# Initialisation of the constant-one and statistics columns on the vector engine

A Trainium2 kernel in raw Bass, reviewed for correctness before it was run.

## The reference

~~~python
import jax, jax.numpy as jnp
from jax import lax
import numpy as np
D_MODEL = 2048
BATCH = 1
SEQ = 256
DEPTH = 1
MEM_LEN = 256
EPS = 1e-6
GN_EPS = 1e-5
ROPE_THETA = 10000.0
HEAD_DIM = 64
ATT_Q_HEADS = 16
ATT_KV_HEADS = 2
ATT_WIDTH = ATT_Q_HEADS * HEAD_DIM
WINDOW = 128
BLOCK = 128
RET_HEADS = 4
RET_HEAD_DIM = 256
RET_WIDTH = RET_HEADS * RET_HEAD_DIM
RET_CHUNK = 128
MIX_WIDTH = ATT_WIDTH + RET_WIDTH
ATT_KV_WIDTH = ATT_KV_HEADS * HEAD_DIM
IN_COLS = ATT_WIDTH + 2 * ATT_KV_WIDTH + 4 * RET_WIDTH
XATT_HEADS = 4
XATT_HEAD_DIM = 128
XATT_WIDTH = XATT_HEADS * XATT_HEAD_DIM
PEER_HEADS = 8
PEER_N_KEYS = 128
PEER_N_EXPERTS = PEER_N_KEYS * PEER_N_KEYS
PEER_QUERY_DIM = 256
PEER_HALF_DIM = PEER_QUERY_DIM // 2
PEER_TOPK = 16
PEER_TOKEN_BLOCK = 128
kernel_name = "hymba_swa_retnet_peer_hybrid"
def rmsnorm(x, g):
    xf = x.astype(jnp.float32)
    y = xf * lax.rsqrt(jnp.mean(xf * xf, axis=-1, keepdims=True) + EPS)
    return (y * g.astype(jnp.float32)).astype(x.dtype)
def rope(x, positions):
    dh = x.shape[-1]
    inv_freq = ROPE_THETA ** (-jnp.arange(0, dh, 2, dtype=jnp.float32) / dh)
    ang = positions.astype(jnp.float32)[..., None] * inv_freq
    cos = jnp.cos(ang)[:, :, None, :]
    sin = jnp.sin(ang)[:, :, None, :]
    xf = x.astype(jnp.float32)
    x1, x2 = xf[..., : dh // 2], xf[..., dh // 2:]
    out = jnp.concatenate([x1 * cos - x2 * sin, x2 * cos + x1 * sin], axis=-1)
    return out.astype(x.dtype)
def sliding_window_attention(q, k, v, sinks):
    B, S = q.shape[0], q.shape[1]
    nb = S // BLOCK
    G = ATT_Q_HEADS // ATT_KV_HEADS
    qb = q.reshape(B, nb, BLOCK, ATT_KV_HEADS, G, HEAD_DIM)
    kb = k.reshape(B, nb, BLOCK, ATT_KV_HEADS, HEAD_DIM)
    vb = v.reshape(B, nb, BLOCK, ATT_KV_HEADS, HEAD_DIM)
    pad = ((0, 0), (1, 0), (0, 0), (0, 0), (0, 0))
    kk = jnp.concatenate([jnp.pad(kb, pad)[:, :-1], kb], axis=2)
    vv = jnp.concatenate([jnp.pad(vb, pad)[:, :-1], vb], axis=2)
    scores = jnp.einsum('bnqhgd,bnkhd->bnhgqk', qb, kk).astype(jnp.float32) * (HEAD_DIM ** -0.5)
    qi = jnp.arange(BLOCK)[:, None] + BLOCK
    ki = jnp.arange(2 * BLOCK)[None, :]
    band = (qi - ki >= 0) & (qi - ki < WINDOW)
    blk = jnp.arange(nb)[:, None, None]
    valid = band[None] & ((blk > 0) | (ki[None] >= BLOCK))
    scores = jnp.where(valid[None, :, None, None], scores, -jnp.inf)
    sink = sinks.astype(jnp.float32).reshape(ATT_KV_HEADS, G)[None, None, :, :, None, None]
    sink = jnp.broadcast_to(sink, scores.shape[:-1] + (1,))
    probs = jax.nn.softmax(jnp.concatenate([scores, sink], axis=-1), axis=-1)[..., :-1]
    out = jnp.einsum('bnhgqk,bnkhd->bnqhgd', probs.astype(v.dtype), vv)
    return out.reshape(B, S, ATT_Q_HEADS, HEAD_DIM)
def retention(q, k, v):
    B, S = q.shape[0], q.shape[1]
    C = RET_CHUNK
    nc = S // C
    qc = q.astype(jnp.float32).reshape(B, nc, C, RET_HEADS, RET_HEAD_DIM)
    kc = k.astype(jnp.float32).reshape(B, nc, C, RET_HEADS, RET_HEAD_DIM) * (RET_HEAD_DIM ** -0.5)
    vc = v.astype(jnp.float32).reshape(B, nc, C, RET_HEADS, RET_HEAD_DIM)
    log_gamma = jnp.log1p(-jnp.exp2(-5.0 - jnp.arange(RET_HEADS, dtype=jnp.float32)))
    idx = jnp.arange(C, dtype=jnp.float32)
    diff = idx[:, None] - idx[None, :]
    decay = jnp.where(diff[None] >= 0, jnp.exp(jnp.maximum(diff, 0.0)[None] * log_gamma[:, None, None]), 0.0)
    inner = jnp.einsum('bnihd,bnjhd->bnhij', qc, kc) * decay[None, None]
    inner_out = jnp.einsum('bnhij,bnjhe->bnihe', inner, vc)
    zeta = jnp.exp((C - 1 - idx)[None, :] * log_gamma[:, None])
    xi = jnp.exp((idx + 1)[None, :] * log_gamma[:, None])
    kv = jnp.einsum('bnjhd,hj,bnjhe->bnhde', kc, zeta, vc)
    chunk_decay = jnp.exp(C * log_gamma)[None, :, None, None]
    def step(state, kv_n):
        return state * chunk_decay + kv_n, state
    init = jnp.zeros((B, RET_HEADS, RET_HEAD_DIM, RET_HEAD_DIM), jnp.float32)
    _, states = lax.scan(step, init, jnp.moveaxis(kv, 1, 0))
    states = jnp.moveaxis(states, 0, 1)
    cross = jnp.einsum('bnihd,hi,bnhde->bnihe', qc, xi, states)
    return (inner_out + cross).reshape(B, S, RET_HEADS, RET_HEAD_DIM)
def hybrid_mixer(xn, positions, w_in, sinks, att_gain, ret_gain, w_out):
    B, S, _ = xn.shape
    dt = xn.dtype
    h = xn @ w_in
    splits = [ATT_WIDTH, ATT_WIDTH + ATT_KV_WIDTH, ATT_WIDTH + 2 * ATT_KV_WIDTH]
    base = ATT_WIDTH + 2 * ATT_KV_WIDTH
    splits += [base + RET_WIDTH, base + 2 * RET_WIDTH, base + 3 * RET_WIDTH]
    qa, ka, va, qr, kr, vr, gr = jnp.split(h, splits, axis=-1)
    qa = rope(qa.reshape(B, S, ATT_Q_HEADS, HEAD_DIM), positions)
    ka = rope(ka.reshape(B, S, ATT_KV_HEADS, HEAD_DIM), positions)
    va = va.reshape(B, S, ATT_KV_HEADS, HEAD_DIM)
    oa = sliding_window_attention(qa, ka, va, sinks).astype(jnp.float32)
    oa = oa * lax.rsqrt(jnp.mean(oa * oa, axis=-1, keepdims=True) + EPS)
    oa = oa.reshape(B, S, ATT_WIDTH) * att_gain.astype(jnp.float32)
    qr = rope(qr.reshape(B, S, RET_HEADS, RET_HEAD_DIM), positions)
    kr = rope(kr.reshape(B, S, RET_HEADS, RET_HEAD_DIM), positions)
    vr = vr.reshape(B, S, RET_HEADS, RET_HEAD_DIM)
    orr = retention(qr, kr, vr)
    mu = jnp.mean(orr, axis=-1, keepdims=True)
    var = jnp.mean(jnp.square(orr - mu), axis=-1, keepdims=True)
    orr = ((orr - mu) * lax.rsqrt(var + GN_EPS)).reshape(B, S, RET_WIDTH) * ret_gain.astype(jnp.float32)
    orr = orr * jax.nn.silu(gr.astype(jnp.float32))
    y = jnp.concatenate([oa, orr], axis=-1).astype(dt)
    return y @ w_out
def memory_cross_attention(xn, memn, w_xq, w_xk, w_xv, w_xo):
    B, S, _ = xn.shape
    M = memn.shape[1]
    q = (xn @ w_xq).reshape(B, S, XATT_HEADS, XATT_HEAD_DIM)
    k = (memn @ w_xk).reshape(B, M, XATT_HEADS, XATT_HEAD_DIM)
    v = (memn @ w_xv).reshape(B, M, XATT_HEADS, XATT_HEAD_DIM)
    s = jnp.einsum('bshd,bmhd->bhsm', q, k).astype(jnp.float32) * (XATT_HEAD_DIM ** -0.5)
    p = jax.nn.softmax(s, axis=-1).astype(v.dtype)
    o = jnp.einsum('bhsm,bmhd->bshd', p, v).reshape(B, S, XATT_WIDTH)
    return o @ w_xo
def peer_ffn(xn, w_pq, sub_keys, expert_u, expert_v):
    B, S, D = xn.shape
    T = B * S
    xt = xn.reshape(T, D)
    q = (xt @ w_pq).reshape(T, PEER_HEADS, 2, PEER_HALF_DIM)
    s = jnp.einsum('thpd,hpkd->thpk', q, sub_keys).astype(jnp.float32)
    s1, i1 = lax.top_k(s[:, :, 0], PEER_TOPK)
    s2, i2 = lax.top_k(s[:, :, 1], PEER_TOPK)
    cand_s = (s1[..., :, None] + s2[..., None, :]).reshape(T, PEER_HEADS, PEER_TOPK * PEER_TOPK)
    cand_i = (i1[..., :, None] * PEER_N_KEYS + i2[..., None, :]).reshape(T, PEER_HEADS, PEER_TOPK * PEER_TOPK)
    top_s, top_pos = lax.top_k(cand_s, PEER_TOPK)
    experts = jnp.take_along_axis(cand_i, top_pos, axis=-1)
    gates = jax.nn.softmax(top_s, axis=-1).astype(xn.dtype)
    nblk = T // PEER_TOKEN_BLOCK
    hk = PEER_HEADS * PEER_TOPK
    def block(args):
        xb, eb, gb = args
        u = jnp.take(expert_u, eb, axis=0)
        act = jax.nn.gelu(jnp.einsum('tkd,td->tk', u, xb), approximate=False)
        v = jnp.take(expert_v, eb, axis=0)
        return jnp.einsum('tk,tkd->td', gb * act, v)
    y = lax.map(block, (xt.reshape(nblk, PEER_TOKEN_BLOCK, D),
                        experts.reshape(nblk, PEER_TOKEN_BLOCK, hk),
                        gates.reshape(nblk, PEER_TOKEN_BLOCK, hk)))
    return y.reshape(B, S, D)
def setup_inputs(seed: int = 0) -> dict:
    key = jax.random.key(seed)
    ks = jax.random.split(key, 24)
    nrm = jax.random.normal
    f32 = jnp.float32
    def gain(k, n):
        return 1.0 + 0.02 * nrm(k, (DEPTH, n), f32)
    x = nrm(ks[0], (BATCH, SEQ, D_MODEL), f32)
    mem = nrm(ks[1], (BATCH, MEM_LEN, D_MODEL), f32)
    offsets = jax.random.randint(ks[2], (BATCH, 1), 0, 4096, dtype=jnp.int32)
    positions = offsets + jnp.arange(SEQ, dtype=jnp.int32)[None, :]
    return {
        "x": x,
        "mem": mem,
        "positions": positions,
        "mix_norm_gain": gain(ks[3], D_MODEL),
        "w_in": nrm(ks[4], (DEPTH, D_MODEL, IN_COLS), f32) * D_MODEL ** -0.5,
        "att_sinks": nrm(ks[5], (DEPTH, ATT_Q_HEADS), f32),
        "att_out_gain": gain(ks[6], ATT_WIDTH),
        "ret_out_gain": gain(ks[7], RET_WIDTH),
        "w_out": nrm(ks[8], (DEPTH, MIX_WIDTH, D_MODEL), f32) * MIX_WIDTH ** -0.5,
        "cross_norm_gain": gain(ks[9], D_MODEL),
        "mem_norm_gain": gain(ks[10], D_MODEL),
        "w_xq": nrm(ks[11], (DEPTH, D_MODEL, XATT_WIDTH), f32) * D_MODEL ** -0.5,
        "w_xk": nrm(ks[12], (DEPTH, D_MODEL, XATT_WIDTH), f32) * D_MODEL ** -0.5,
        "w_xv": nrm(ks[13], (DEPTH, D_MODEL, XATT_WIDTH), f32) * D_MODEL ** -0.5,
        "w_xo": nrm(ks[14], (DEPTH, XATT_WIDTH, D_MODEL), f32) * XATT_WIDTH ** -0.5,
        "ffn_norm_gain": gain(ks[15], D_MODEL),
        "w_peer_q": nrm(ks[16], (DEPTH, D_MODEL, PEER_HEADS * PEER_QUERY_DIM), f32) * D_MODEL ** -0.5,
        "peer_sub_keys": nrm(ks[17], (DEPTH, PEER_HEADS, 2, PEER_N_KEYS, PEER_HALF_DIM), f32) * PEER_HALF_DIM ** -0.5,
        "peer_u": nrm(ks[18], (DEPTH, PEER_N_EXPERTS, D_MODEL), f32) * D_MODEL ** -0.5,
        "peer_v": nrm(ks[19], (DEPTH, PEER_N_EXPERTS, D_MODEL), f32) * (PEER_HEADS * PEER_TOPK) ** -0.5,
        "final_norm_gain": 1.0 + 0.02 * nrm(ks[20], (D_MODEL,), f32),
    }
def reference(x, mem, positions, mix_norm_gain, w_in, att_sinks, att_out_gain, ret_out_gain, w_out,
              cross_norm_gain, mem_norm_gain, w_xq, w_xk, w_xv, w_xo, ffn_norm_gain,
              w_peer_q, peer_sub_keys, peer_u, peer_v, final_norm_gain):
    for l in range(DEPTH):
        x = x + hybrid_mixer(rmsnorm(x, mix_norm_gain[l]), positions, w_in[l], att_sinks[l],
                             att_out_gain[l], ret_out_gain[l], w_out[l])
        x = x + memory_cross_attention(rmsnorm(x, cross_norm_gain[l]), rmsnorm(mem, mem_norm_gain[l]),
                                       w_xq[l], w_xk[l], w_xv[l], w_xo[l])
        x = x + peer_ffn(rmsnorm(x, ffn_norm_gain[l]), w_peer_q[l], peer_sub_keys[l], peer_u[l], peer_v[l])
    return rmsnorm(x, final_norm_gain)
_drawn_inputs = setup_inputs
def setup_inputs(seed=0):
    import zlib
    import numpy as np
    out = dict(_drawn_inputs(seed))
    spreads = {}
    factors = {'att_sinks': 8.0,
     'att_out_gain': 4.74,
     'ret_out_gain': 8.0,
     'cross_norm_gain': 8.0,
     'mem_norm_gain': 8.0,
     'ffn_norm_gain': 52.975,
     'final_norm_gain': 8.286}
    for name, (base, spread) in spreads.items():
        noise = np.random.default_rng([zlib.crc32(name.encode()), seed]).standard_normal(out[name].shape)
        drawn = base * np.exp(spread * noise) if base else spread * noise
        out[name] = __import__('jax').numpy.asarray(drawn.astype(out[name].dtype))
    for name, factor in factors.items():
        out[name] = (out[name] * factor).astype(out[name].dtype)
    return out
~~~

## The kernel before

This version passed the check below.

Parts that the change does not touch are left out, as marked.

~~~python
from contextlib import ExitStack
import concourse.bass as bass
from concourse import mybir
F32 = mybir.dt.float32
F32R = mybir.dt.float32r
BF16 = mybir.dt.bfloat16
I32 = mybir.dt.int32
U32 = mybir.dt.uint32
ALU = mybir.AluOpType
ACT = mybir.ActivationFunctionType
AX = mybir.AxisListType.X
P = 128
T = 256
TB = T // P
D = 2048
DC = D // P
EPS = 1e-6
GN_EPS = 1e-5
HD, QH, KVH = 64, 16, 2
RH, RD = 4, 256
XH, XD = 4, 128
PH, NK, TOPK = 8, 128, 16
HP = 2 * PH
QA, KA, VA = 0, 1024, 1152
QR, KR, VR, GR = 1280, 2304, 3328, 4352
IN_COLS = 5376
PW = 1024
RAW, FIRST_LOADS = 6, 4
SPL, GPL = 3, 4
BODY = 12
X_CHUNKS = [slice(0, 2), slice(2, 4), slice(4, 8), slice(8, 12), slice(12, 16)]
IN_TILES = [(0, 512), (512, 512), (1024, 256)] + [(QR + 512 * n, 512) for n in range(8)]
W_IN = 0
W_XK = W_IN + DC * IN_COLS // PW
W_OUT = W_XK + 8
W_XQ = W_OUT + 32
W_XV = W_XQ + 8
W_XO = W_XV + 8
W_PQ = W_XO + 8
FRONT = W_PQ + 32
U0 = FRONT
V0 = U0 + 2 * NK
END = V0 + 2 * NK
assert FRONT % BODY == 0
N_IN = 9
N_XK = N_IN + 1
N_OUT = N_XK + 4
N_XQ = N_OUT + 1
N_XV = N_XQ + 1
N_XO = N_XV + 4
N_PQ = N_XO + 4
A_X, A_MEM, A_Y, A_X1, A_MEM2, A_O, A_X2, A_NORMED = 0, 8, 16, 24, 32, 40, 44, 52
T_Y, T_X1, T_X2 = 0, 8, 16
CHUNKS_PER_BODY = BODY // 2
C_TABLES, C_GATE = 48, 54
C_ONES = C_GATE - 2
GROUPS = 3
TS = P // GROUPS
TD = T - TS
PER = -(-P // GROUPS)
TOK_PAIRS = TD // 2
RING = 3
ACT_BANKS = 3
FOLD_BODY = 10
OPENING, SPARE_BLOCKS, VECTOR_LOW = 8, 5, 8
LAST_BODY = 2 * NK // BODY - 1
RESIDUAL = (FOLD_BODY * BODY + 2, LAST_BODY * BODY + 6)
GAINED_AT, ROWS_FROM, WEIGHTS_AT_PIECE, ROWS_UNTIL = 8, 9, 127, 240
ADDED_AT = (*range(244, 242 + 2 * GROUPS, 2), 251)
# ... lines 70 to 75 left out
PAIRS_PER_BODY = 10
assert CHUNKS_PER_BODY % ACT_BANKS == 0 and V0 % 2 == 0 and U0 % BODY == 0
U_BODIES = 2 * NK // BODY
REST = 2 * NK - U_BODIES * BODY
BIG = NK * T
H_AT = 0
XT_AT = 4096
ANG_AT = 8192
Y_AT = TB * IN_COLS
GN_AT = Y_AT + TB * D
QAT_AT = GN_AT + D
KT_AT = QAT_AT + 8 * T
P_AT = KT_AT + 2 * T
PT_AT = P_AT + 1088
KX_AT = P_AT + 2048
VX_AT = KX_AT + 1024
CS_AT = VX_AT + 1024
DEC_AT = CS_AT + 2 * TB * 160
MASK_AT = DEC_AT + 512
ZETA_AT = MASK_AT + 256
INV_AT = ZETA_AT + 8
XI_AT, QXI_AT = VX_AT, VX_AT + 512
QRT_AT = INV_AT + 160
KRT_AT = QRT_AT + RH * 512
IT_AT = KRT_AT + 2 * 512
ST_AT = IT_AT + RH * 256
KZ_AT = ST_AT + 2 * 512
SMALL_AT = KZ_AT + 2 * 256
IDENT_AT = BIG - P
IOTA_AT = IDENT_AT - P
GAIN_AT = IOTA_AT - 6 * DC
ONES_AT = SMALL_AT + 64
DIAG_AT = ONES_AT + P
RB_AT = DIAG_AT + T
BN_AT = RB_AT + T
assert BN_AT + 64 <= GAIN_AT
MEMT_AT = QAT_AT
MEM_AT = QRT_AT
assert MEMT_AT + DC * T <= KX_AT
X1_AT, QXT_AT, TMP_AT = 0, 8192, 4096
ZH_AT = Y_AT + 48
ZL_AT = ZH_AT + DC * T
XR_AT = QRT_AT
PX_AT, PXT_AT = 4096, 6144
HEAD_BANK = (0, 1, 2, 7)
NORM_STEPS = 4
QPT_AT = 19456
C_FREE = QPT_AT // TD
SK_AT = QPT_AT + HP * T
S_AT = SK_AT + HP * P
assert ZL_AT + DC * T <= QPT_AT and ZH_AT >= QXT_AT + XH * T and TMP_AT + DC * T <= ZH_AT
TK_AT = S_AT + TB * HP * P
SEL_AT = NK * TD
PICK_AT = SEL_AT + GROUPS * P
IDX_AT = PICK_AT + 3 * PER + 1
SUMS_AT = IDX_AT + PER
XG_AT = -(-(SUMS_AT + 2 * PER) // 64) * 64
LATE_AT = XG_AT + D
assert SK_AT <= SEL_AT and SUMS_AT + 2 * PER <= TK_AT and LATE_AT + ACT_BANKS * TD <= GAIN_AT
SS, VAR, ROOT, R = 0, 10, 20, 30
N_X, N_MEM, N_X1, N_X2, N_LAST = 0, 2, 4, 6, 8
A_SS, A_VAR, A_ROOT, A_R = 40, 72, 104, 136
R_VAR, R_ROOT, R_R = 168, 176, 184
MX, RV, UNREAD = 192, 216, 9
CM, NM, SM, CR, SC = 40, 48, 56, 64, 72
LAST_SS = 76
SPARSE_R, ONE = 19, 29
TOP = 80
# ... lines 144 to 146 left out
PI = 3.14159250
def hymba_layer(nc, x, mem, x_t, mem_t, pos, gain_cols, gain_rows, w_front, w_u, w_v, sub_keys, sinks,
                ident_d, iota_d, mask_d, decay_d, zeta_d, xi_d, inv_d, u_rows, v_rows, sparse_d, x2_dram, x2t_dram, out, out_rows):
    ctx = ExitStack()
    with ctx:
        def sb(name, shape, dt=F32):
            return ctx.enter_context(nc.sbuf_tensor(name, shape, dt))
        def sem(name):
            return ctx.enter_context(nc.semaphore(name))
        in_big = ExitStack()
        in_big.enter_context(nc.sbuf_tensor("below_z", [P, ZH_AT], F32))
        zh = in_big.enter_context(nc.sbuf_tensor("zh", [P, DC, T], F32R))
        zl = in_big.enter_context(nc.sbuf_tensor("zl", [P, DC, T], F32R))
# ... lines 160 to 167 left out
        i2_table = of_u.enter_context(nc.sbuf_tensor("i2_table", [P, T], F32))
        hot2_rows = of_u.enter_context(nc.sbuf_tensor("hot2_rows", [P, 2, 2, 2, P], F32R))
        of_u.enter_context(nc.sbuf_tensor("hot_skew", [P, 16], F32))
        hot1_row = of_u.enter_context(nc.sbuf_tensor("hot1_row", [P, 2, P], F32R))
# ... lines 172 to 174 left out
        x_parts = first.enter_context(nc.sbuf_tensor("x_parts", [P, 2, DC, T], F32R))
# ... lines 176 to 179 left out
        ps = ctx.enter_context(nc.psum_tensor("ps", [P, 8, 512], F32))
# ... lines 181 to 197 left out
        H = at(H_AT, TB, IN_COLS)
        Y = at(Y_AT, TB, D)
        QAT = at(QAT_AT, 8, T)
        KT = at(KT_AT, KVH, T)
        PR = at(P_AT, 1088)
        PT = at(PT_AT, 8, P)
        KX = at(KX_AT, XH, T)
        VX = at(VX_AT, TB, XH * XD)
        CS = at(CS_AT, 2, TB, 160)
        DEC = at(DEC_AT, RH, P)
        MASK = at(MASK_AT, 2, P)
        ZETA = at(ZETA_AT, RH)
        XI = at(XI_AT, RH, P)
        QXI = at(QXI_AT, 2, 2, P)
        INV = at(INV_AT, 160)
        QRT = at(QRT_AT, RH, 2, T)
        KRT = at(KRT_AT, 2, 2, T)
        IT = at(IT_AT, RH, TB, P)
        ST = at(ST_AT, 2, 2, RD)
        KZ = at(KZ_AT, 2, RD)
        SINK = at(SMALL_AT, QH)
        POSI = at(SMALL_AT + 16, TB).bitcast(I32)
        POSF = at(SMALL_AT + 18, TB)
        NEG_SINK = at(SMALL_AT + 24, QH)
        ANG = at(ANG_AT, 3, TB * 160)
        TURN = at(ANG_AT + 1280, 2, TB * 160).bitcast(I32)
        XT = at(XT_AT, DC, T)
        XT_SQ, X_SUM = at(Y_AT, DC, T), at(QAT_AT, T)
        MEMT = at(MEMT_AT, DC, T)
        GAIN = at(GAIN_AT, 6, DC)
        ONES = at(ONES_AT, P)
        DIAG = at(DIAG_AT, TB, P)
        RB = at(RB_AT, T)
        BN = at(BN_AT, TB * RH, 6)
        MV = at(BN_AT + 48, TB * RH, 2)
        TMP = at(TMP_AT, DC, T)
        X1 = at(X1_AT, TB, D)
        XR = at(XR_AT, TB, D)
        QXT = at(QXT_AT, XH, T)
        WARM = at(QRT_AT, 512)
        PX = at(PX_AT, XH * TB, T)
        PXT = at(PXT_AT, XH, TB, T)
        QPT = at(QPT_AT, HP, T)
        SK = at(SK_AT, HP, NK)
        S = at(S_AT, TB * PH, 2 * NK)
        W = at(0, NK, TD)
        SEL = at(SEL_AT, GROUPS, P)
        PICK = at(PICK_AT, 3 * PER + 1)
        PICK_GATE, PICK_R = at(PICK_AT + 2 * PER, PER), at(PICK_AT + 3 * PER, 1)
        IDX, SUMS, WEIGHTS = (at(IDX_AT + k * PER, PER) for k in range(3))
        X_GAINED = at(XG_AT, D)
        X_S = x2_back[:, 0]
        ROW = [x2_back[:, 1], gather_low[:, 0], gather_low[:, 1]]
        X2_BACK = [x2_back[:, h, 0:8 * TD].rearrange("p (a b) -> p a b", a=8) for h in range(2)]
        FIRST = X2_BACK[0]
        LATE = at(LATE_AT, ACT_BANKS, TD)
        SUM_SQ, ONE_SQ = (at(LATE_AT + k * TD, TD) for k in range(2))
        Y_S, ADDEND = X_GAINED[0:TS], [ROW[1 + k % 2][0:TS] for k in range(GROUPS + 1)]
        SQ, OUT = at(0, DC, TD), at(DC * TD, DC, TD)
        SECOND = at(2 * DC * TD, 8, TD)
        LAST_VAR, LAST_ROOT, LAST_R = (at(10240 + k * TD, TD) for k in range(3))
        LAST_T, LAST_R_PS = ps[:, 1, 0:TD], ps[:, 2, 0:TD]
        LAST_ONES = at(12288, P)
# ... lines 261 to 440 left out
        def _(act):
# ... lines 442 to 590 left out
                    do[what](k)
                if j == 4:
                    act.wait_ge(x2_out, 16)
                if j % 2 == 1 and j >= 5:
                    gelu(0, j // 2 - 2)
            def body(i):
                for j in range(BODY):
                    high(j, i, U0)
                    if j % 2 == 1:
                        gelu(i * CHUNKS_PER_BODY - ACT_BANKS, j // 2 - 2 + ACT_BANKS)
            with act.Fori(1, C_TABLES // CHUNKS_PER_BODY - 1) as i:
                body(i)
            act.wait_ge(top_ready, 1)
            act.dma_start(SEL, sparse_d.rearrange("p (a b) -> p a b", a=GROUPS)).then_inc(sparse_in, 16)
            GE = at(TK_AT, TB * PH, TOPK)
            nc.scalar.activation(GE, GE, ACT.Exp).then_inc(top_exp, 1)
            body(C_TABLES // CHUNKS_PER_BODY - 1)
            with act.Fori(C_TABLES // CHUNKS_PER_BODY, C_GATE // CHUNKS_PER_BODY) as i:
                body(i)
            with act.Fori(C_GATE // CHUNKS_PER_BODY, NK // CHUNKS_PER_BODY) as i:
                for j in range(BODY):
                    high(j, i, U0)
                    if j % 2 == 1:
                        gelu_in_place(i * CHUNKS_PER_BODY - ACT_BANKS, j // 2 - 2 + ACT_BANKS)
            for j in range(NK // CHUNKS_PER_BODY * BODY, 2 * NK):
                high(j, 0, U0)
                if j % 2 == 1:
                    gelu_in_place(0, j // 2 - 2)
            def high_v(i, j):
                high(j, i, V0)
            def gated_high(k0, j):
                nc.scalar.activation(gate_parts[:, j % GPL, 0, :], W[:, k0 + j, :], ACT.Copy).then_inc(ghi_done, 1)
            high_v(0, 0)
            gelu_in_place(0, NK - 2)
            act.wait_ge(gated, TOK_PAIRS)
            gated_high(0, 0)
            gated_high(0, 1)
            high_v(0, 1)
            act.wait_ge(used, V0)
            gelu_in_place(0, NK - 1)
            high_v(0, 2)
            gated_high(0, 2)
            gated_high(0, 3)
            def load_addend(k):
                source = x2_dram if k == GROUPS - 1 else X_GAINED[(k + 1) * TS:(k + 2) * TS, :]
                act.dma_start(ADDEND[k], source).then_inc(group_in[k], 16)
            def load_back(h):
                act.dma_start(X2_BACK[h], x2t_dram[:, 8 * h:8 * h + 8, :]).then_inc(x2_in, 16)
            for j in range(3, BODY):
                high_v(0, j)
                if j == 4:
                    act.wait_ge(act_taken, NK)
                if j == 3:
                    for g in range(GROUPS):
                        act.dma_start(X_S[g * TS:(g + 1) * TS, :], x2_dram).then_inc(x_s_in, 16)
                    act.dma_start(X_GAINED, gain_rows[0].partition_broadcast(P)).then_inc(gain_s_in, 16)
                gated_high(0, j + 1)
            with act.Fori(1, FOLD_BODY - 1) as i:
                for j in range(BODY):
                    high_v(i, j)
                    gated_high(i * BODY, j + 1)
            for j in range(BODY):
                high_v(FOLD_BODY - 1, j)
                gated_high((FOLD_BODY - 1) * BODY, j + 1)
                if j == 6:
                    load_back(0)
            for j in range(BODY):
                high_v(FOLD_BODY, j)
                gated_high((FOLD_BODY * BODY + j + 1) % NK - (j + 1), j + 1)
                if j == 5:
                    act.wait_ge(rows_taken, PER)
                    nc.scalar.activation(WEIGHTS, SUMS, ACT.Gelu, scale=PICK_R).then_inc(sparse_gelu, 1)
            with act.Fori(FOLD_BODY + 1, LAST_BODY - 1) as i:
                for j in range(BODY):
                    high_v(i, j)
                    gated_high(i * BODY - NK, j + 1)
            for j in range(BODY):
                high_v(LAST_BODY - 1, j)
                gated_high((LAST_BODY - 1) * BODY - NK, j + 1)
            for j in range(BODY):
                high_v(LAST_BODY, j)
                gated_high(LAST_BODY * BODY - NK, j + 1)
                if j == 0:
                    load_back(1)
                if j == 1:
                    act.wait_ge(rows_taken, 2 * PER)
                    load_addend(0)
                    load_addend(1)
                if j == 6:
                    for k in range(2, GROUPS):
                        act.wait_ge(group_added, k - 1)
                        load_addend(k)
                if j == 8:
                    act.wait_ge(group_added, GROUPS - 1)
                    act.dma_start(ADDEND[GROUPS], gain_rows[1].partition_broadcast(TS)).then_inc(last_gain_s_in, 16)
            for j in range(2 * NK // BODY * BODY, 2 * NK):
                high_v(0, j)
                if j + 1 < 2 * NK:
                    gated_high(-NK, j + 1)
                for c in range((j % 4) * 2, (j % 4) * 2 + 2):
                    act.wait_ge(first_squared, c + 1)
                    nc.scalar.activation(FIRST[:, c, :], FIRST[:, c, :], ACT.Copy, scale=GAIN[:, 5, c:c + 1]).then_inc(first_gained, 1)
            root(10, VAR + N_LAST, ROOT + N_LAST, 1)
            nc.scalar.activation(stats[:, UNREAD:UNREAD + 1], stats[:, VAR + N_LAST:VAR + N_LAST + 1], ACT.Abs_reciprocal_sqrt)
            act.wait_ge(glo_done, NK)
            for c in range(8):
                act.wait_ge(second_joined, c + 1)
                nc.scalar.activation(SQ[:, c, :], SECOND[:, c, :], ACT.Square).then_inc(sq_act, 1)
            act.wait_ge(var_ready, 11)
            nc.scalar.activation(LAST_ROOT, LAST_VAR, ACT.Abs_reciprocal_sqrt).then_inc(root_ready, 1)
            for count, m0, m1 in ((1, 0, 2), (2, 2, SPARE_BLOCKS)):
                act.wait_ge(y_first, count)
                act.dma_start(out[:, m0:m1, :], OUT[:, m0:m1, :]).then_inc(out_done, 16)
        @block.vector
        def _(dve):
            n = [0]
            def step(ins):
                n[0] += 1
                ins.then_inc(dve_step, 1)
                dve.wait_ge(dve_step, n[0])
            def inverse_root(count, var, rt, to, cols, ready=None, scratch=None):
                v, t, r = stats[:, var:var + cols], stats[:, rt:rt + cols], stats[:, to:to + cols]
                dve.wait_ge(root_ready, count)
                if scratch is not None:
                    nc.vector.reciprocal(ps[:, scratch, 0:cols], t)
                step(nc.vector.reciprocal(r, t))
                if scratch is not None:
                    t = ps[:, scratch, 0:cols]
                    step(nc.vector.tensor_tensor(t, t, r, ALU.mult))
                    step(nc.vector.tensor_tensor(t, t, v, ALU.mult))
                    step(nc.vector.tensor_scalar(t, t, -0.5, 1.5, ALU.mult, ALU.add))
                    ins = nc.vector.tensor_tensor(r, t, r, ALU.mult)
                    if ready is None:
                        step(ins)
                    else:
                        ins.then_inc(ready, 1)
                    return
                step(nc.vector.tensor_tensor(t, r, r, ALU.mult))
                step(nc.vector.tensor_tensor(t, t, v, ALU.mult))
                step(nc.vector.tensor_scalar(t, t, -0.5, 1.5, ALU.mult, ALU.add))
                ins = nc.vector.tensor_tensor(r, r, t, ALU.mult)
                if ready is None:
                    step(ins)
                else:
                    ins.then_inc(ready, 1)
            def variances(which):
                if which == N_X:
                    dve.wait_ge(x_sums_out, 1)
                    sums = ps[:, 6, 0:TB]
                else:
                    dve.wait_ge(squares, which)
                    sums = stats[:, SS + which:SS + which + 2]
                nc.vector.tensor_scalar(stats[:, VAR + which:VAR + which + 2], sums, 1.0 / D, EPS, ALU.mult, ALU.add).then_inc(var_ready, 1)
            def inverse_rms(count, which, scratch=None):
                inverse_root(count, VAR + which, ROOT + which, R + which, 2, scratch=scratch)
            def split_low(v, b, count=1):
                dve.wait_ge(xh_ready, v + b + 1)
                hi, lo = (zh, zl) if v == A_X2 else (xh, xl)
                for m in (2 * b, 2 * b + 1):
                    ins = nc.vector.scalar_tensor_tensor(lo[:, m, :], act_source(v, m), GAIN[:, gain_of[v], m:m + 1],
                                                         hi[:, m, :], ALU.mult, ALU.subtract)
                ins.then_inc(xl_ready, count)
            def diagonal(which):
                for tb in range(TB):
                    ins = nc.vector.tensor_scalar(DIAG[:, tb, :], ident, stats[:, R + which + tb:R + which + tb + 1], None, ALU.mult)
                ins.then_inc(diag_ready, 1)
            def inverse_by_token(count, bank):
                dve.wait_ge(rb_ready, count)
                nc.vector.tensor_copy(RB, bank).then_inc(rb_out, 1)
                dve.wait_ge(rb_out, count)
            nc.vector.memset(WARM, 0.0).then_inc(warm_ready, 1)
            dve.wait_ge(gain_in, 16)
            split_low(A_X, 0)
            for part, ready, done in ((slice(0, PW // 2), hi_half, lo_half), (slice(PW // 2, PW), hi_done, lo_done)):
                dve.wait_ge(ready, 1)
                nc.vector.tensor_tensor(wlo[:, 0, part], raw[:, 0, part], whi[:, 0, part], ALU.subtract).then_inc(done, 1)
            for b in range(1, VECTOR_LOW):
                split_low(A_X, b)
                dve.wait_ge(hi_done, b + 1)
                nc.vector.tensor_tensor(wlo[:, b % SPL, :], raw[:, b % RAW, :], whi[:, b % SPL, :], ALU.subtract).then_inc(lo_done, 1)
            nc.vector.memset(stats[:, SPARSE_R:ONE + 1], 1.0)
            dve.wait_ge(xt_squared, 4)
            nc.vector.reduce_sum(X_SUM, XT_SQ.rearrange("p m t -> p t m"), AX).then_inc(x_summed, 1)
            dve.wait_ge(angle_in, 2 * 16)
            step(nc.vector.tensor_copy(POSF, POSI))
            for tb in range(TB):
                ins = nc.vector.tensor_scalar(ANG[:, 2, tb * 160:(tb + 1) * 160], INV, POSF[:, tb:tb + 1], None, ALU.mult)
            step(ins)
            turns = ps[:, 4:6, 0:TB * 160]
            for k, shift in ((0, 0.0), (1, 0.25)):
                ins = nc.vector.tensor_scalar(turns[:, k, :], ANG[:, 2, :], 0.15915494309189535, shift, ALU.mult, ALU.add)
            step(ins)
            step(nc.vector.tensor_copy(TURN, turns))
            variances(N_X)
            step(nc.vector.tensor_copy(turns, TURN))
            both = ANG[:, 2, :].unsqueeze(1).broadcast_to([P, 2, TB * 160])
            step(nc.vector.scalar_tensor_tensor(ANG[:, 0:2, :], turns, -C1, both, ALU.mult, ALU.add))
            step(nc.vector.scalar_tensor_tensor(ANG[:, 0:2, :], turns, -C2, ANG[:, 0:2, :], ALU.mult, ALU.add))
            step(nc.vector.scalar_tensor_tensor(turns, turns, -C3, ANG[:, 0:2, :], ALU.mult, ALU.add))
            step(nc.vector.tensor_scalar(turns[:, 1, :], turns[:, 1, :], PI / 2, None, ALU.add))
            nc.vector.tensor_scalar(ANG[:, 0:2, :], turns, PI, -PI, ALU.min, ALU.max).then_inc(angles, 1)
            inverse_rms(1, N_X)
            def memory_inverse(_):
                dve.wait_ge(const_in, 6 * 16)
                step(nc.vector.tensor_copy(iota[:, :], IOTA_F32))
                step(nc.vector.tensor_scalar(NEG_SINK, SINK, -1.0, None, ALU.mult))
                variances(N_MEM)
                inverse_rms(2, N_MEM)
                nc.vector.memset(ONES, 1.0)
                dve.wait_ge(ident_in, 16)
                diagonal(N_MEM)
            def turned(t, heads, half, tab, out):
                x = [ps[:, 2 * (t % 2) + tb, 0:heads * 2 * half].rearrange("p (n two f) -> p n two f", two=2, f=half)
                     for tb in range(TB)]
                crossed = [at(GN_AT + 512 * tb, heads, 2, half) for tb in range(TB)]
                r = [stats[:, R + N_X + tb:R + N_X + tb + 1] for tb in range(TB)]
                sin, cos = ([CS[:, k, tb, tab:tab + half].unsqueeze(1) for tb in range(TB)] for k in range(2))
                for tb in range(TB):
                    for k in range(2):
                        ins = nc.vector.scalar_tensor_tensor(crossed[tb][:, :, k, :], x[tb][:, :, 1 - k, :], r[tb],
                                                             sin[tb].broadcast_to([P, heads, half]), ALU.mult, ALU.mult)
                step(ins)
                for tb in range(TB):
                    for k in range(2):
                        ins = nc.vector.scalar_tensor_tensor(x[tb][:, :, k, :], x[tb][:, :, k, :], r[tb],
                                                             cos[tb].broadcast_to([P, heads, half]), ALU.mult, ALU.mult)
                step(ins)
                for tb in range(TB):
                    for k, op in ((0, ALU.subtract), (1, ALU.add)):
                        ins = out(tb, k, x[tb][:, :, k, :], crossed[tb][:, :, k, :], op)
                return ins
            def in_tile(t):
                c0, w = IN_TILES[t]
                dve.wait_ge(used, TILE_END[t])
                if t == 0:
                    dve.wait_ge(sincos, 1)
                plain = 0 if t < 2 or 3 <= t < 7 else P if t == 2 else w
                for tb in range(TB):
                    if plain:
                        ins = nc.vector.tensor_scalar(H[:, tb, c0 + w - plain:c0 + w], ps[:, 2 * (t % 2) + tb, w - plain:w],
                                                      stats[:, R + N_X + tb:R + N_X + tb + 1], None, ALU.mult)
                if t == 2:
                    def twice(tb, k, x, other, op):
                        to = at(P_AT + tb * KVH * P, KVH, 2, HD)[:, :, :, k * HD // 2:(k + 1) * HD // 2]
                        shape = [P, KVH, 2, HD // 2]
                        return nc.vector.tensor_tensor(to, x.unsqueeze(2).broadcast_to(shape), other.unsqueeze(2).broadcast_to(shape), op)
                    ins = turned(t, KVH, HD // 2, 0, twice)
                elif t < 7:
                    half, tab = (HD // 2, 0) if t < 2 else (RD // 2, 32)
                    def in_place(tb, k, x, other, op):
                        to = H[:, tb, c0:c0 + w].rearrange("p (n two f) -> p n two f", two=2, f=half)
                        return nc.vector.tensor_tensor(to[:, :, k, :], x, other, op)
                    ins = turned(t, w // (2 * half), half, tab, in_place)
                ins.then_inc(tile_out, 1)
                dve.wait_ge(tile_out, 1 + t)
            def qk_copies(g):
                dve.wait_ge(qk_T, g + 1)
                b = 4 if g == 0 else 6
                if g == 0:
                    nc.vector.tensor_copy(KT, ps[:, 6, :].rearrange("p (a b) -> p a b", a=2))
                nc.vector.tensor_copy(QAT[:, 4 * g:4 * g + 4, :],
                                      ps[:, b:b + 2, :].rearrange("p a (b c) -> p (a b) c", b=2)).then_inc(qk_copied, 1)
            def softmax_in(b):
                g, tb, h0, h1, w = BATCH[b]
                m = h1 - h0
                pr = PR[:, 0:m * (w + 1)].rearrange("p (a b) -> p a b", a=m)[:, :, 0:w]
                src = ps[:, 4:6, :].rearrange("p a b -> p (a b)")[:, 0:m * w].rearrange("p (a b) -> p a b", a=m)
                mask = MASK.rearrange("p a b -> p (a b)")[:, 2 * P - w:2 * P].unsqueeze(1).broadcast_to([P, m, w])
                dve.wait_ge(scores, b + 1)
                if b:
                    dve.wait_ge(p_T, b)
                nc.vector.scalar_tensor_tensor(pr, src, HD ** -0.5, mask, ALU.mult, ALU.add).then_inc(scores_read, 1)
                dve.wait_ge(scores_read, b + 1)
                mx = stats[:, MX:MX + m]
                step(nc.vector.reduce_max(mx, pr, AX))
                mx2 = mx.rearrange("p (b a) -> p b a", b=2)
                neg_sink = NEG_SINK[:, h0:h1].rearrange("p (a b) -> p b a", b=2)
                nc.vector.scalar_tensor_tensor(mx2, mx2, -1.0, neg_sink, ALU.mult, ALU.min).then_inc(exp_in, 1)
            def softmax_sum(b):
                g, tb, h0, h1, w = BATCH[b]
                m = h1 - h0
                dve.wait_ge(exp_out, b + 1)
                r = stats[:, RV + 8 * (b % 2):RV + 8 * (b % 2) + m]
                step(nc.vector.reciprocal(r, r))
            def o_rows(b):
                g, tb, h0, h1, w = BATCH[b]
                m = h1 - h0
                dve.wait_ge(o_ready, b + 1)
                r = stats[:, RV + 8 * (b % 2):RV + 8 * (b % 2) + m]
                nc.vector.tensor_tensor(Y[:, tb, h0 * HD:h1 * HD].rearrange("p (a b d) -> p a b d", b=2, d=HD),
                                        ps[:, 6, 0:m * HD].rearrange("p (a b d) -> p a b d", b=2, d=HD),
                                        r.rearrange("p (b a) -> p a b", b=2).unsqueeze(3).broadcast_to([P, m // 2, 2, HD]),
                                        ALU.mult).then_inc(o_out, 1)
            def p_copies(b):
                dve.wait_ge(p_T, b + 1)
                nc.vector.tensor_copy(PT, ps[:, 6:8, :].rearrange("p a (b c) -> p (a b) c", b=4)).then_inc(p_copied, 1)
            def r_copies(r):
                dve.wait_ge(r_T, r + 1)
                if r >= 2:
                    dve.wait_ge(ret_o, r - 1)
                q = ps[:, 4, :].rearrange("p (a b) -> p a b", a=2)
                nc.vector.tensor_copy(QRT[:, r], q)
                nc.vector.tensor_tensor(QXI[:, r % 2], q[:, :, P:T], XI[:, r, :].unsqueeze(1).broadcast_to([P, 2, P]), ALU.mult)
                nc.vector.tensor_copy(KRT[:, r % 2], ps[:, 5, :].rearrange("p (a b) -> p a b", a=2)).then_inc(r_copied, 1)
            def inner_decay(r):
                dve.wait_ge(inner, r + 1)
                nc.vector.tensor_tensor(IT[:, r], ps[:, 6 + r % 2, 0:T].rearrange("p (a b) -> p a b", a=TB),
                                        DEC[:, r, :].unsqueeze(1).broadcast_to([P, TB, P]), ALU.mult).then_inc(inner_out, 1)
            def kz_rows(r):
                if r >= 2:
                    dve.wait_ge(state, r - 1)
                nc.vector.tensor_scalar(KZ[:, r % 2, :], H[:, 0, KR + r * RD:KR + (r + 1) * RD], ZETA[:, r:r + 1],
                                        None, ALU.mult).then_inc(kz_ready, 1)
            def state_copy(r):
                dve.wait_ge(state, r + 1)
                nc.vector.tensor_copy(ST[:, r % 2], ps[:, 5, :].rearrange("p (a b) -> p a b", a=2)).then_inc(state_out, 1)
            SQA = at(GN_AT, 2, 1024)
            def att_variances(_):
                dve.wait_ge(o_out, len(BATCH))
                step(nc.vector.tensor_tensor(SQA, Y[:, :, 0:1024], Y[:, :, 0:1024], ALU.mult))
                ms = stats[:, A_SS:A_SS + 32].rearrange("p (a b) -> p a b", a=TB)
                for tb in range(TB):
                    ins = nc.vector.reduce_sum(ms[:, tb, :], SQA[:, tb, :].rearrange("p (a b) -> p a b", a=QH), AX)
                step(ins)
                nc.vector.tensor_scalar(stats[:, A_VAR:A_VAR + 32], stats[:, A_SS:A_SS + 32], 1.0 / HD, EPS,
                                        ALU.mult, ALU.add).then_inc(var_ready, 1)
            def att_norm(_):
                inverse_root(3, A_VAR, A_ROOT, A_R, 32)
                for tb in range(TB):
                    ya = Y[:, tb, 0:1024].rearrange("p (a b) -> p a b", a=QH)
                    r = stats[:, A_R + 16 * tb:A_R + 16 * tb + 16]
                    ins = nc.vector.tensor_tensor(ya, ya, r.unsqueeze(2).broadcast_to([P, QH, HD]), ALU.mult)
                ins.then_inc(y_ready, 1)
            def ret_moments(r):
                dve.wait_ge(ret_o, r + 1)
                for tb in range(TB):
                    ins = nc.vector.bn_stats(BN[:, r * TB + tb, :], ps[:, 6 + r % 2, tb * RD:(tb + 1) * RD])
                step(ins)
                for tb in range(TB):
                    ins = nc.vector.bn_aggr(MV[:, r * TB + tb, :], BN[:, r * TB + tb, :])
                step(ins)
                nc.vector.tensor_scalar(stats[:, R_VAR + TB * r:R_VAR + TB * r + TB], MV[:, TB * r:TB * r + TB, 1], GN_EPS, None,
                                        ALU.add).then_inc(var_ready, 1)
            def ret_rows(r):
                inverse_root(4 + r, R_VAR + TB * r, R_ROOT + TB * r, R_R + TB * r, TB)
                for tb in range(TB):
                    k = r * TB + tb
                    ins = nc.vector.tensor_scalar(Y[:, tb, 1024 + r * RD:1024 + (r + 1) * RD], ps[:, 6 + r % 2, tb * RD:(tb + 1) * RD],
                                                  MV[:, k, 0:1], stats[:, R_R + k:R_R + k + 1], ALU.subtract, ALU.mult)
                ins.then_inc(ret_o_out, 1)
            def gated_rows(k):
                dve.wait_ge(ret_o_out, 2 * k + 2)
                dve.wait_ge(gate_ready, k + 1)
                for tb in range(TB):
                    y = Y[:, tb, 1024 + 512 * k:1024 + 512 * (k + 1)]
                    ins = nc.vector.tensor_tensor(y, ps[:, 2 * ((9 + k) % 2) + tb, :], y, ALU.mult)
                ins.then_inc(y_ready, 1)
            def memory_keys(_):
                dve.wait_ge(used, W_XK + 8)
                nc.vector.tensor_tensor(KX, ps[:, 2:6, 0:T], RB.unsqueeze(1).broadcast_to([P, XH, T]), ALU.mult).then_inc(tile_out, 1)
            do = {"tile": in_tile, "memory": memory_inverse, "qk": qk_copies, "sin": softmax_in, "ssum": softmax_sum,
# ... lines 952 to 1090 left out
            ROWS = TB * PH
            GE = small(ROWS, TOPK)
            CH = small(2, ROWS * TOPK)
# ... lines 1094 to 1098 left out
            LOW = -3.0e38
# ... lines 1100 to 1293 left out
            for j in range(2, 2 * NK):
# ... lines 1295 to 1322 left out
                if j == 252:
                    dve.wait_ge(group_added, GROUPS)
                    step(nc.vector.tensor_tensor_reduce(ADDEND[GROUPS - 1], Y_S, Y_S, 1.0, 0.0, ALU.mult, ALU.add,
                                                        stats[0:TS, SPARSE_R:SPARSE_R + 1]))
                    nc.vector.tensor_scalar(stats[:, VAR + N_LAST:VAR + N_LAST + 1], stats[:, SPARSE_R:SPARSE_R + 1], 1.0 / D, EPS,
                                            ALU.mult, ALU.add).then_inc(var_ready, 1)
            assert done == 2 * PER
# ... lines 1330 to 1355 left out
        def _(pe):
# ... lines 1357 to 1501 left out
            def x_sums(_):
                pe.wait_ge(x_summed, 1)
                for tb in range(TB):
                    ins = nc.tensor.matmul(ps[:, 6, tb:tb + 1], X_SUM[:, tb * P:(tb + 1) * P], stats[:, ONE:ONE + 1], start=True, stop=True)
                ins.then_inc(x_sums_out, 1)
            do = {"xs": x_sums, "qk": qk_transposes, "s": head_scores, "pt": p_transposes, "o": head_outputs, "rt": r_transposes,
# ... lines 1508 to 1668 left out
            CH = at(TK_AT + 256, 2, T)
            GE = at(TK_AT, T)
# ... lines 1671 to 1794 left out
BATCH = [(g, tb, h0, h1, w) for g in range(KVH) for tb, h0, h1, w in
         ((0, 8 * g, 8 * g + 8, P), (1, 8 * g, 8 * g + 4, 2 * P), (1, 8 * g + 4, 8 * g + 8, 2 * P))]
TILE_END = []
# ... lines 1798 to 1801 left out
PE_POINTS = {_half(3, 0): [("qk", 0)], _half(3, 1): [("qk", 1), ("s", 0)]}
# ... lines 1803 to 1814 left out
ACT_POINTS = {}
# ... lines 1816 to 1867 left out
DVE_ORDER = [("tile", 0), ("tile", 1), ("memory", 0), ("tile", 2), ("rb", 0), ("qk", 0), ("tile", 3), ("qk", 1), ("sin", 0)]
# ... lines 1869 to 1892 left out
def kernel(**inputs):
# ... lines 1894 to 1920 left out
    arrays = {
# ... lines 1922 to 1928 left out
        "c_ident": np.eye(P, dtype=np.float32), "c_iota": np.tile(i.astype(np.float32), (P, 1)),
        "c_mask": np.where(mask, 0.0, -1e30).astype(np.float32).reshape(P, 2 * P),
        "c_decay": decay.astype(np.float32).transpose(1, 0, 2).reshape(P, RH * P),
        "c_zeta": zeta.astype(np.float32), "c_xi": np.tile(xi.T.astype(np.float32).reshape(1, RH * P), (P, 1)),
# ... lines 1933 to 1937 left out
    args = [nc.dram_tensor(f"in_{k}", v.shape, mybir.dt.from_np(v.dtype), kind="ExternalInput").ap()
            for k, v in arrays.items()]
    x2_dram = nc.dram_tensor("x2_scratch", (TS, D), F32, kind="Internal").ap()
    x2t_dram = nc.dram_tensor("x2t_scratch", (P, DC, TD), F32, kind="Internal").ap()
    out = nc.dram_tensor("out_0", (P, DC, TD), F32, kind="ExternalOutput").ap()
    out_rows = nc.dram_tensor("out_1", (TS, D), F32, kind="ExternalOutput").ap()
# ... lines 1944 to 1948 left out
~~~

## The change

The vector engine sets up the column of ones that the tensor engine multiplies by when it sums the squared inputs over partitions. The change narrows that memset to the single column `ONE`. The columns between `SPARSE_R` and `ONE` are left to the instructions that compute their values later. The rest of the schedule and all semaphore counts stay as they were.

~~~diff
--- before.py
+++ after.py
@@ -767,9 +767,9 @@
             for b in range(1, VECTOR_LOW):
                 split_low(A_X, b)
                 dve.wait_ge(hi_done, b + 1)
                 nc.vector.tensor_tensor(wlo[:, b % SPL, :], raw[:, b % RAW, :], whi[:, b % SPL, :], ALU.subtract).then_inc(lo_done, 1)
-            nc.vector.memset(stats[:, SPARSE_R:ONE + 1], 1.0)
+            nc.vector.memset(stats[:, ONE:ONE + 1], 1.0)
             dve.wait_ge(xt_squared, 4)
             nc.vector.reduce_sum(X_SUM, XT_SQ.rearrange("p m t -> p t m"), AX).then_inc(x_summed, 1)
             dve.wait_ge(angle_in, 2 * 16)
             step(nc.vector.tensor_copy(POSF, POSI))
~~~

## The check

The check is the build for the chip, then a run in the instruction-level simulator with its race detector on. The run must end, and the outputs must be finite and agree with the reference within bounds. The ways it can end:

A. it passes
B. a data race: two accesses to the same memory (SBUF, PSUM or DRAM) that nothing orders, a PSUM bank conflict among them
C. a semaphore race: a wait that different increments can meet, or an increment or clear that is not ordered with a wait and can change what the wait sees
D. deadlock or hang: instructions wait on each other for ever, whether the build finds the cycle, the simulator stops, or the run times out
E. NaN or inf turns up in an output or on the way
F. wrong values: finite, but they differ from the reference by more than the check allows
G. a read of memory that was never written or still holds another tile's data, or an access out of bounds
H. the build refuses the kernel: no space, an operand or instruction that the hardware rules do not allow, or a check of the builder such as low-precision accumulation
I. the chip stops the program with an error

## The review, before the run

**What changed.** `SPARSE_R, ONE = 19, 29`. The old memset wrote 1.0 to `stats` columns 19 to 28 and to 29, on all 128 partitions. The new one writes column 29 only. Each of columns 19 to 28 therefore needs a full writer before its first reader.

**Column 29, `ONE`.** `x_sums` reads `stats[:, ONE:ONE + 1]` after `pe.wait_ge(x_summed, 1)`. That increment sits on the `reduce_sum` that follows the memset on the same engine. The order is the same as in the version that passed. Safe.

**Columns 20 to 28, `ROOT`.** `ROOT = 20`, and the offsets N_X, N_MEM, N_X1, N_X2 and N_LAST give 20:22, 22:24, 24:26, 26:28 and 28.
- `inverse_root` reads each of these only after `dve.wait_ge(root_ready, count)`, so the scalar engine's root has written them first.
- `root(10, VAR + N_LAST, ROOT + N_LAST, 1)` covers column 28.
- The 1.0 was never the value used here. Safe.

**Column 19, `SPARSE_R`.** This is the place that deserves the least trust. At `j == 252` the writer is `tensor_tensor_reduce(ADDEND[GROUPS - 1], Y_S, Y_S, ...)`, accumulating into `stats[0:TS, SPARSE_R:SPARSE_R + 1]`.
- `TS = P // GROUPS` = 128 // 3 = 42, so only partitions 0 to 41 are written.
- The next instruction is `tensor_scalar(stats[:, VAR + N_LAST:VAR + N_LAST + 1], stats[:, SPARSE_R:SPARSE_R + 1], 1.0 / D, EPS, ...)`. It reads all 128 partitions.
- Partitions 42 to 127, 86 rows, previously held 1.0 from the memset.

**Another writer for those 86 rows.**
- `variances` writes `VAR + which` for two columns, at most 16:18. Column 18 is `VAR + N_LAST`.
- The attention and retention statistics start at column 40.
- `UNREAD` is column 9.
- No line shown writes column 19 on partitions 42 and up before this read. The parts left out could, but the old memset starting exactly at `SPARSE_R` suggests that it was the filler.

**Consequence.** Never-written memory holds NaN in the simulator. The `tensor_scalar` computes NaN * (1/2048) + 1e-6 = NaN in 86 rows of column 18. The scalar engine then takes a root of the whole column, and the visible line `activation(stats[:, UNREAD:UNREAD + 1], stats[:, VAR + N_LAST:VAR + N_LAST + 1], ACT.Abs_reciprocal_sqrt)` also reads all 128 rows.

**Does the NaN reach an output?** Probably not. `Y_S` is `X_GAINED[0:TS]`, `out_rows` has `TS` rows, and the vector lanes do not mix partitions (the Trainium skill, "VectorE: DVE Perf Modes"). Rows 0 to 41 get correct sums. The failure thus depends on non-finite values, or the unwritten read itself, being caught at the instruction. If only the outputs are examined, the kernel could pass. The kernel's use of -1e30 and -3.0e38 in place of infinities, and the old filler itself, suggest that intermediates are checked.

**Semaphores and ordering.** No `then_inc` or `wait_ge` changes.
- The reduction into column 19 is wrapped in `step(...)`, so the following `tensor_scalar` waits for it.
- `var_ready` still counts the same. No new race or deadlock appears.

**Shapes and build.** A [128, 1] fp32 memset in SBUF is legal. `ONE` lies inside the `stats` columns already in use.

**Numerics.** The written rows compute the same values as before, and no bound moves.

**Choice between E and G.** The cause is an unwritten read. It shows itself as NaN in the input and result of the `tensor_scalar`, because the simulator supplies NaN for such memory.

Chances: A 12%, B 1%, C 1%, D 1%, E 46%, F 1%, G 36%, H 1%, I 1%.

Forecast: E

## The result

The version read memory that it had not written, or went out of bounds.

~~~text
RuntimeError: Attempt to read data for sbuf tensor stats (id: 14) accessed memory that's partially uninitialized
~~~

## The repair

A later version passed the same check. Against the failing version:

~~~diff
--- before.py
+++ after.py
@@ -762,18 +762,19 @@
             dve.wait_ge(gain_in, 16)
             split_low(A_X, 0)
             for part, ready, done in ((slice(0, PW // 2), hi_half, lo_half), (slice(PW // 2, PW), hi_done, lo_done)):
                 dve.wait_ge(ready, 1)
                 nc.vector.tensor_tensor(wlo[:, 0, part], raw[:, 0, part], whi[:, 0, part], ALU.subtract).then_inc(done, 1)
             for b in range(1, VECTOR_LOW):
                 split_low(A_X, b)
                 dve.wait_ge(hi_done, b + 1)
                 nc.vector.tensor_tensor(wlo[:, b % SPL, :], raw[:, b % RAW, :], whi[:, b % SPL, :], ALU.subtract).then_inc(lo_done, 1)
+            nc.vector.memset(stats[:, SPARSE_R:SPARSE_R + 1], 1.0)
             nc.vector.memset(stats[:, ONE:ONE + 1], 1.0)
             dve.wait_ge(xt_squared, 4)
             nc.vector.reduce_sum(X_SUM, XT_SQ.rearrange("p m t -> p t m"), AX).then_inc(x_summed, 1)
             dve.wait_ge(angle_in, 2 * 16)
             step(nc.vector.tensor_copy(POSF, POSI))
             for tb in range(TB):
                 ins = nc.vector.tensor_scalar(ANG[:, 2, tb * 160:(tb + 1) * 160], INV, POSF[:, tb:tb + 1], None, ALU.mult)
             step(ins)
             turns = ps[:, 4:6, 0:TB * 160]
~~~

## Why

**The fault.** `SPARSE_R, ONE = 19, 29`. The old line `nc.vector.memset(stats[:, SPARSE_R:ONE + 1], 1.0)` filled columns 19 to 29 of `stats` on all 128 partitions. The change keeps only column 29. Column 19 then has one writer in the lines shown, and that writer does not cover every partition.

**The partial writer.** At `j == 252` the `tensor_tensor_reduce` puts its sum in `stats[0:TS, SPARSE_R:SPARSE_R + 1]`. With `GROUPS = 3` and `TS = P // GROUPS`, `TS` is 42, so partitions 0 to 41 are written.

**The full reader.** The next instruction is `nc.vector.tensor_scalar(stats[:, VAR + N_LAST:VAR + N_LAST + 1], stats[:, SPARSE_R:SPARSE_R + 1], 1.0 / D, EPS, ...)`. Its input is column 19 on all 128 partitions. Of these, 128 − 42 = 86 have no writer left.

The two instructions are correctly ordered by `step(...)`. Waiting does not help, because no line shown writes the missing rows.

**How the message arises.** The tool says that a read of `stats` touched memory that is "partially uninitialized". An operand with 42 written and 86 unwritten rows fits that wording. The run stops at the read, so no NaN has to travel to an output.

**The other uncovered columns.** The change also exposed columns 20 to 28, which belong to `ROOT` (20) plus the offsets 0 to 8. In the lines shown, the pairs of `N_X` and `N_MEM` are read by `inverse_root` after `dve.wait_ge(root_ready, count)`, that is, after the scalar engine's root. The calls that read columns 24 to 28 are in the parts left out.

**The repair.** The added line `nc.vector.memset(stats[:, SPARSE_R:SPARSE_R + 1], 1.0)` restores the filler on column 19 for all 128 partitions. The memset of column 29 stays as it was in the failing version, and columns 20 to 28 stay unfilled. Since that version passed, column 19 is the only one of the ten that needed the fill.

The repair is a real initialisation. Rows 0 to 41 of column 19 are overwritten later by the reduction. Rows 42 to 127 keep 1.0, which gives 1/2048 + 1e-6 in column 18, a positive number of which the following root is finite. In the lines shown, the last row result is `TS` rows high: `Y_S` is `X_GAINED[0:TS]` and `out_rows` is `(TS, D)`. As far as these lines go, the 1.0 is thus a harmless filler and supplies no value that the result needs.

An alternative is to narrow to `0:TS` the `tensor_scalar`, every later reader of column 18 and every later reader of what is computed from it, such as column 28. This is not run, and one visible reader, the `activation` into `stats[:, UNREAD:UNREAD + 1]`, also takes all partitions.

**What is not settled.** The message names the tensor but neither the column nor the instruction. The passing repair fixes the column. That the `tensor_scalar` at `j == 252` is the reader that stopped the run rests on its being the only full-height reader of column 19 in the lines shown. A further reader in the parts left out cannot be excluded.

## On a chip

By the lines shown, probably no harm to the result: the 86 rows would hold whatever bytes SBUF had, and the Trainium skill's page "VectorE: DVE Perf Modes" states that each partition lane runs independently, so rows 0 to 41 would be unaffected. This rests on that page, on the scalar engine's root of column 18 also being taken partition by partition, and on the code's `TS`-row output. No run on a chip is shown, and readers in the parts left out could change it.

## The review in hindsight

The review found the cause exactly: column 19, `TS` = 42, a full-height `tensor_scalar`, 86 rows without a writer. It also cleared columns 20 to 28, and the repair agrees, because it leaves them unfilled. It then chose another letter, E instead of G.

The step that went wrong is: "It shows itself as NaN in the input and result of the `tensor_scalar`, because the simulator supplies NaN for such memory." This assumed that the defect would first be noticed through a value. The unwritten operand exists before any arithmetic, so a check of the read itself comes before any check of the result.

The supporting argument from -1e30 and -3.0e38 concerns values that are written. It says nothing about how an operand with unwritten rows is treated. The review's own row count, 42 written and 86 not, already described a read of unwritten memory as the first event. Its remark that the NaN probably reaches no output could not decide between the two letters, because E also covers NaN on the way.

## What to carry to other kernels

When a memset is narrowed, list every column it used to cover and find for each a writer that covers the same partitions as its widest reader. In the simulator, a column written on `0:TS` and read on `:` by a vector-engine instruction such as this `tensor_scalar` depends on an earlier write of the other rows, even when the extra rows feed nothing. Correct ordering between writer and reader does not close this question. Such a read can stop the simulator at the operand, before any NaN reaches an output.
